# A change to a kernel

A Trainium2 kernel in raw Bass. Each change is traced through the code before it is run; then its result is given, and at the end why.

## The inputs

From the reference program:

~~~python
D_MODEL = 1024
BATCH = 1
SEQ = 512
DEPTH = 2
CHUNK = 64
Q_BLOCK = 128
N_HEADS = 8
QK_NOPE_DIM = 128
QK_ROPE_DIM = 64
V_HEAD_DIM = 128
Q_LORA_RANK = 512
KV_LORA_RANK = 256
ROPE_THETA = 10000.0
MAX_POS_OFFSET = 16384
CONV_WIDTH = 3
D_FF = ((8 * D_MODEL // 3 + 255) // 256) * 256
RMS_EPS = 1e-6
N_MLA_LAYERS = (DEPTH + 1) // 2
N_CONV_LAYERS = DEPTH // 2
MLA_IN_DIM = Q_LORA_RANK + KV_LORA_RANK + QK_ROPE_DIM
kernel_name = "hybrid_mla_shortconv_swiglu_trunk"
_drawn_inputs = setup_inputs
def setup_inputs(seed: int = 0) -> dict:
    key = jax.random.key(seed)
    ks = jax.random.split(key, 24)
    def w(k, shape, fan_in):
        return jax.random.normal(k, shape, jnp.float32) * (fan_in ** -0.5)
    def gain(k, shape):
        return 1.0 + 0.05 * jax.random.normal(k, shape, jnp.float32)
    x = jax.random.normal(ks[0], (BATCH, SEQ, D_MODEL), jnp.float32)
    offset = jax.random.randint(ks[1], (BATCH, 1), 0, MAX_POS_OFFSET, dtype=jnp.int32)
    positions = (offset + jnp.arange(SEQ, dtype=jnp.int32)[None, :]).astype(jnp.int32)
    L_a, L_b = N_MLA_LAYERS, N_CONV_LAYERS
    return {
        "x": x,
        "positions": positions,
        "mla_norm": gain(ks[2], (L_a, D_MODEL)),
        "mla_w_in": w(ks[3], (L_a, D_MODEL, MLA_IN_DIM), D_MODEL),
        "mla_g_cq": gain(ks[4], (L_a, Q_LORA_RANK)),
        "mla_g_ckv": gain(ks[5], (L_a, KV_LORA_RANK)),
        "mla_w_uq": w(ks[6], (L_a, Q_LORA_RANK, N_HEADS * (QK_NOPE_DIM + QK_ROPE_DIM)), Q_LORA_RANK),
        "mla_w_ukv": w(ks[7], (L_a, KV_LORA_RANK, N_HEADS * (QK_NOPE_DIM + V_HEAD_DIM)), KV_LORA_RANK),
        "mla_w_o": w(ks[8], (L_a, N_HEADS * V_HEAD_DIM, D_MODEL), N_HEADS * V_HEAD_DIM),
        "conv_norm": gain(ks[9], (L_b, D_MODEL)),
        "conv_w_in": w(ks[10], (L_b, D_MODEL, 3 * D_MODEL), D_MODEL),
        "conv_w": w(ks[11], (L_b, CONV_WIDTH, D_MODEL), CONV_WIDTH),
        "conv_w_out": w(ks[12], (L_b, D_MODEL, D_MODEL), D_MODEL),
        "ffn_norm": gain(ks[13], (DEPTH, D_MODEL)),
        "ffn_w_gate": w(ks[14], (DEPTH, D_MODEL, D_FF), D_MODEL),
        "ffn_w_up": w(ks[15], (DEPTH, D_MODEL, D_FF), D_MODEL),
        "ffn_w_down": w(ks[16], (DEPTH, D_FF, D_MODEL), D_FF),
        "final_norm": gain(ks[17], (D_MODEL,)),
    }
def setup_inputs(seed=0):
    import zlib
    import numpy as np
    out = dict(_drawn_inputs(seed))
    spreads = {}
    factors = {'mla_norm': 3.256,
     'mla_g_cq': 5.611,
     'mla_g_ckv': 3.639,
     'ffn_norm': 3.196,
     'conv_norm': 4.398}
    for name, (base, spread) in spreads.items():
        noise = np.random.default_rng([zlib.crc32(name.encode()), seed]).standard_normal(out[name].shape)
        drawn = base * np.exp(spread * noise) if base else spread * noise
        out[name] = __import__('jax').numpy.asarray(drawn.astype(out[name].dtype))
    for name, factor in factors.items():
        out[name] = (out[name] * factor).astype(out[name].dtype)
    return out
~~~

## The kernel

This version passes the check below. Parts that the changes do not touch are left out, as marked.

~~~python
from collections import Counter
from contextlib import ExitStack, contextmanager
import math
import numpy as np
import concourse.bass as bass
from concourse import mybir
F32 = mybir.dt.float32
F32R = mybir.dt.float32r
I32 = mybir.dt.int32
ALU = mybir.AluOpType
ACT = mybir.ActivationFunctionType
AX_X = mybir.AxisListType.X
ds = bass.ds
P = 128
SEQ = 512
TOK = SEQ // P
D = 1024
KD = D // P
HEADS, NOPE, ROPE, VDIM = 8, 128, 64, 128
QRANK, KVRANK = 512, 256
KQ, KKV = QRANK // P, KVRANK // P
D_FF = (8 * D // 3 + 255) // 256 * 256
KF = D_FF // P
CONV = 3
EPS = 1e-6
SCALE = 1.0 / math.sqrt(NOPE + ROPE)
HALF = ROPE // 2
SLOT = KD * 2 * P
PAIRS = HEADS // 2
DOWN_K = [range(0, 8), range(8, 16), range(16, KF)]
UQ_N = KQ * 2 * (NOPE + ROPE)
UKV_N = KKV * 2 * (NOPE + VDIM)
KR_N = KD * 2 * ROPE
DOWN_N = [len(ks) * 2 * P for ks in DOWN_K]
DOWN_AHEAD = (DOWN_N * 3)[2:8]
VEC_ROWS = [("mla_norm", KD), ("mla_g_cq", KQ), ("mla_g_ckv", KKV), ("ffn_norm0", KD), ("conv_norm", KD),
            ("ffn_norm1", KD), ("final_norm", KD), ("conv_w", CONV * KD)]
VEC = {}
for _name, _rows in VEC_ROWS:
    VEC[_name] = sum(r for _, r in VEC_ROWS[:len(VEC)])
N_VEC = sum(r for _, r in VEC_ROWS)
FREQ, SIGN, HALF_PI = N_VEC, N_VEC + 1, N_VEC + 2
PT_STEP = 3 * P
QN, QR = 0, 2 * SEQ
KN = QR + SEQ
VV = KN + 2 * SEQ
PT = [VV + TOK * 2 * VDIM, VV + TOK * 2 * VDIM + TOK * PT_STEP + P]
OO = PT[1] + TOK * PT_STEP + P
CKV = OO + (HEADS - KKV) * SEQ
MASK_Q = OO + HEADS * SEQ
MASK_K = MASK_Q + P
assert MASK_K + P <= KF * SEQ
PI_BELOW = 3.1415925
ROUND = 1.5 * 2.0 ** 23
MASKED = -float(2.0 ** 93)
Q_BANKS, K_BANKS, V_BANKS, TURNED, HEAD_BANKS = (4, 5, 6), (1, 2), (4, 5), (7, 0), (3, 7)
W_O_BANKS = ((4, 5), (1, 2))
ROUND_USES = dict(b0=6, b1=3, b2=3, b3=3, b4=2, b5=2, b6=1, b7=5)
PROB = [[h * 1280 + x for x in (0, 128, 384, 768)] for h in range(2)]
def two_pi_parts():
    rest, parts = 2 * math.pi, []
    for _ in range(2):
        exponent = math.floor(math.log2(rest))
        unit = 2.0 ** (exponent - 11)
        parts.append(math.floor(rest / unit) * unit)
        rest -= parts[-1]
    return parts + [rest]
class Tally:
    def __init__(self):
        self.base, self.here, self.per, self.i = Counter(), Counter(), {}, None
    def add(self, name, k=1):
        self.here[name] += k
        return self.now(name)
    def now(self, name):
        n = self.base[name] + self.here[name]
        per = self.per.get(name, 0)
        return n if self.i is None or not per else self.i * per + n
    @contextmanager
    def loop(self, engine, rounds, **per):
        self.base, self.here = self.base + self.here, Counter()
        with engine.Fori(0, rounds) as i:
            self.per, self.i = per, i
            yield i
            assert dict(+self.here) == per, (dict(self.here), per)
        self.base += Counter({k: v * rounds for k, v in per.items()})
        self.here, self.per, self.i = Counter(), {}, None
def wait(engine, semaphore, count):
    if not (isinstance(count, int) and count == 0):
        engine.wait_ge(semaphore, count)
def turned_view(t, h, qi):
    c0 = PT[h] + qi * P
    return t[:, c0:c0 + TOK * PT_STEP].rearrange("p (j c) -> p j c", j=TOK)[:, 0:qi + 1, 0:P]
def build(nc, xt, positions, vectors, weights_in, out):
    with ExitStack() as ctx:
        def sb(name, cols, dt=F32):
            return ctx.enter_context(nc.sbuf_tensor(name, [P, cols], dt))
        def sem(name):
            return ctx.enter_context(nc.semaphore(name))
        xT = sb("xT", KD * SEQ)
        a_hi, a_lo = sb("a_hi", KD * SEQ, F32R), sb("a_lo", KD * SEQ, F32R)
# ... lines 101 to 104 left out
        work = sb("work", 6 * SEQ)
        cos, sin = sb("cos", SEQ), sb("sin", SEQ)
        rstd = sb("rstd", SEQ)
        acc = sb("acc", SEQ)
        sq = sb("sq", SEQ)
        ident, ones = sb("ident", P), sb("ones", P)
        vec = sb("vec", N_VEC + 3)
        row_max, exp_bias, row_sum, row_inv = (sb(n, 8) for n in ("row_max", "exp_bias", "row_sum", "row_inv"))
        token_rms = sb("token_rms", TOK)
        query_scale = sb("query_scale", TOK)
        eps = sb("eps", 1)
        bank = [ctx.enter_context(nc.psum_tensor(f"bank{b}", [P, SEQ], F32)) for b in range(8)]
        A, MID = (a_hi, a_lo), (mid_hi, mid_lo)
        LATENT = tuple(t[:, CKV:CKV + KKV * SEQ] for t in MID)
        HEAD_OUT = tuple(t[:, OO:OO + HEADS * SEQ] for t in MID)
        def tile(t, m, n=SEQ):
            return t[:, m * SEQ:m * SEQ + n]
        def turned_bank(qi):
            return bank[TURNED[qi % 2]][:, 0:(qi + 1) * P].rearrange("p (j c) -> p j c", c=P)
        x_loaded = [sem(f"x_loaded{j}") for j in range(KD // 2)]
        positions_loaded, vectors_loaded = sem("positions_loaded"), sem("vectors_loaded")
# ... lines 126 to 129 left out
        drained = [sem(f"drained{b}") for b in range(8)]
        operand_ready = sem("operand_ready")
        hi_taken = sem("hi_taken")
        squares_added = sem("squares_added")
        stat_summed = sem("stat_summed")
        token_scales = sem("token_scales")
        rms_spread = sem("rms_spread")
        rms_done = sem("rms_done")
        silu_done = sem("silu_done")
        angles_ready, trig_done = sem("angles_ready"), sem("trig_done")
# ... lines 140 to 149 left out
        step = sem("step")
# ... lines 151 to 153 left out
        def _(sp):
            T = Tally()
            def load_x(j):
                sp.dma_start(xT[:, 2 * j * SEQ:2 * (j + 1) * SEQ].rearrange("p (t s) -> p t s", t=2),
                             xt[2 * j * P:2 * (j + 1) * P, :].rearrange("(t p) s -> p t s", p=P)).then_inc(x_loaded[j], 16)
            def load(s, c, n=SLOT):
                wait(sp, w_split[s], T.add(f"slot{s}") - 1)
                sp.dma_start(raw[s][:, 0:n].rearrange("p (o n) -> p o n", o=1),
                             weights_in[ds(c, 1), :, 0:n].rearrange("o p n -> p o n")).then_inc(raw_loaded[s], 16)
            def loads(c0, rounds, sizes):
                per = len(sizes)
                with T.loop(sp, rounds, slot0=per // 2, slot1=per // 2) as i:
                    for k, n in enumerate(sizes):
                        load(k % 2, i * per + (c0 + k), n)
                return c0 + rounds * per
# ... lines 169 to 191 left out
            def do(instruction):
                instruction.then_inc(own, 1)
                n[0] += 1
                pool.wait_ge(own, n[0])
# ... lines 196 to 211 left out
        def _(pe):
            T = Tally()
            def open_bank(b):
                wait(pe, drained[b], T.add(f"b{b}") - 1)
            def taken(b):
                pe.wait_ge(drained[b], T.now(f"b{b}"))
            def product(o, lhs, rhs, start, stop):
                pe.matmul(o, lhs[0], rhs[0], start=start, stop=False, skip_group_check=True)
                pe.matmul(o, lhs[0], rhs[1], start=False, stop=False, skip_group_check=True)
                return pe.matmul(o, lhs[1], rhs[0], start=False, stop=stop, skip_group_check=True)
            def slot(s, c0):
                return w_hi[s][:, c0:c0 + P], w_lo[s][:, c0:c0 + P]
            def operand(buf, k):
                return tile(buf[0], k), tile(buf[1], k)
            def chunk(s, banks, buf, ks=range(KD), first=True, last=True, ready=None):
                pe.wait_ge(w_split[s], T.add(f"slot{s}"))
                if first:
                    for b in banks:
                        open_bank(b)
                k_tiles(s, banks, buf, ks, first, last, ready).then_inc(chunk_done[s], 1)
# ... lines 232 to 239 left out
            def stat(b, tiles):
                pe.wait_ge(squares_added, T.add("squares", tiles))
                open_bank(b)
                pe.matmul(bank[b][:, :], ones[:, :], acc[:, :], start=True, stop=True).then_inc(stat_summed, 1)
            def token_stat(b, tiles):
                pe.wait_ge(squares_added, T.add("squares", tiles))
# ... lines 246 to 257 left out
            def keys(s):
                for h, b in enumerate(K_BANKS):
                    open_bank(b)
                    for k in range(KKV):
                        mm = product(bank[b][:, :], slot(s, (k * 4 + h) * P), operand(LATENT, k), k == 0, k == KKV - 1)
                mm.then_inc(keys_done, 1)
            def values(s):
                for j in range(TOK):
                    b = V_BANKS[j // 2]
                    if j % 2 == 0:
                        open_bank(b)
                    for k in range(KKV):
                        c = tuple(t[:, k * SEQ + j * P:k * SEQ + (j + 1) * P] for t in LATENT)
                        wv = tuple(t[:, (k * 4 + 2) * P:(k * 4 + 4) * P] for t in (w_hi[s], w_lo[s]))
                        mm = product(bank[b][:, j % 2 * 2 * VDIM:(j % 2 + 1) * 2 * VDIM], c, wv, k == 0, k == KKV - 1)
                mm.then_inc(chunk_done[s], 1)
            def scores():
                queries = [T.now("b4") - 1, T.now("b5") - 1]
                pe.wait_ge(rope_ready, T.add("rope"))
                for h in range(2):
# ... lines 278 to 281 left out
                    for qi in range(TOK):
                        L = (qi + 1) * P
# ... lines 284 to 354 left out
            def two_pairs(buf, ready=None):
                with T.loop(pe, 2, slot0=1, slot1=1, b0=1, b1=1, b2=1, b3=1):
                    chunk(0, [0, 1], buf, ready=ready)
                    chunk(1, [2, 3], buf)
            def ffn(made):
                chunk(0, [0, 1], A, ready=made)
                stat(4, KD)
                chunk(1, [2, 3], A)
                with T.loop(pe, KF // 2 - 1, slot0=1, slot1=1, b0=1, b1=1, b2=1, b3=1):
                    chunk(0, [0, 1], A)
                    chunk(1, [2, 3], A)
                made += KD
                with T.loop(pe, 2, slot0=3, slot1=3, b4=1, b5=1, b6=1, b7=1):
                    for c in range(6):
                        pair = c // 3
                        chunk(c % 2, [4 + 2 * pair, 5 + 2 * pair], MID, DOWN_K[c % 3], c % 3 == 0, c % 3 == 2,
                              ready=made if pair == 0 else None)
                return made + KF
# ... lines 373 to 386 left out
        def _(act):
            T = Tally()
            def split(s, n=SLOT):
                k = T.add(f"slot{s}")
                act.wait_ge(raw_loaded[s], k * 16)
                wait(act, chunk_done[s], k - 1)
                act.activation(w_hi[s][:, 0:n], raw[s][:, 0:n], ACT.Copy).then_inc(hi_split[s], 1)
            def rms(b, width):
                act.wait_ge(stat_summed, T.add("stat"))
                act.activation(bank[b][:, :], bank[b][:, :], ACT.Sqrt, bias=eps[:, 0:1], scale=1.0 / width).then_inc(rms_done, 1)
            def token_rms_of(b, width):
                act.wait_ge(stat_summed, T.add("stat"))
                act.activation(token_rms[:, :], bank[b][:, 0:TOK], ACT.Sqrt, bias=eps[:, 0:1], scale=1.0 / width).then_inc(drained[b], 1)
            def take(dst, src):
                act.activation(dst, src, ACT.Copy).then_inc(hi_taken, 1)
            T.add("b1")
            split(0)
            split(1)
            act.wait_ge(vectors_loaded, 16)
            act.wait_ge(angles_ready, 1)
            act.activation(sin[:, :], tile(work, 0), ACT.Sin, scale=vec[:, SIGN:SIGN + 1]).then_inc(trig_done, 1)
            act.activation(tile(work, 1), tile(work, 0), ACT.Abs).then_inc(trig_done, 1)
            act.wait_ge(trig_done, 2)
            act.activation(cos[:, :], tile(work, 1), ACT.Sin, bias=vec[:, HALF_PI:HALF_PI + 1], scale=-1.0).then_inc(trig_done, 1)
            act.wait_ge(ones_made, 1)
            split(0)
            rms(7, D)
            split(1, KR_N)
            rms(6, KVRANK)
            split(0, UKV_N)
            split(1, UQ_N)
            def keys():
                act.wait_ge(keys_done, T.add("keys"))
                for h, b in enumerate(K_BANKS):
                    take(tile(mid_hi[:, KN:], h), bank[b][:, :])
            def queries(s):
                act.wait_ge(chunk_done[s], T.now(f"slot{s}"))
                for h in range(2):
                    take(tile(mid_hi[:, QN:], h), bank[Q_BANKS[h]][:, :])
            def values(s):
                act.wait_ge(chunk_done[s], T.now(f"slot{s}"))
                for h, b in enumerate(V_BANKS):
                    take(tile(mid_hi[:, VV:], h), bank[b][:, :])
            def exps(h):
                for qi in range(TOK):
                    act.wait_ge(max_ready, T.add("max"))
                    k, L = h * TOK + qi, (qi + 1) * P
                    act.activation(work[:, PROB[h][qi]:PROB[h][qi] + L], bank[qi][:, 0:L], ACT.Exp, bias=exp_bias[:, k:k + 1],
                                   scale=query_scale[:, qi:qi + 1], accum_out=row_sum[:, k:k + 1]).then_inc(drained[qi], 1)
            def turned():
                for h in range(2):
                    for qi in range(TOK):
                        act.wait_ge(probs_turned, T.add("turned"))
                        take(turned_view(mid_hi, h, qi), turned_bank(qi))
            keys()
            T.add("b1")
            token_rms_of(6, QRANK)
            queries(1)
            values(0)
            with T.loop(act, PAIRS - 1, slot0=1, slot1=1, keys=1, max=8, turned=8, b1=3):
                exps(0)
                split(0, UQ_N)
                exps(1)
                split(1, UKV_N)
                queries(0)
                turned()
                keys()
                values(1)
                T.add("b1", 3)
            exps(0)
            split(0)
            exps(1)
            split(1)
            turned()
            T.add("b1", 2)
            def stream(rounds, sizes, **drains):
                per = len(sizes)
                with T.loop(act, rounds, slot0=per // 2, slot1=per // 2, **drains):
                    for c, n in enumerate(sizes):
                        split(c % 2, n)
                    T.add("b1", drains.get("b1", 0))
            def silus():
                act.wait_ge(drained[1], T.add("b1"))
                for b in range(2):
                    act.activation(tile(work, 2 + b), tile(work, b), ACT.Silu).then_inc(silu_done, 1)
            def ffn(last):
                split(0)
                rms(4, D)
                silus()
                split(1)
                with T.loop(act, KF // 2 - 1, slot0=1, slot1=1, b1=1):
                    split(0)
                    silus()
                    split(1)
                if last:
                    for c in range(10):
                        split(c % 2, DOWN_AHEAD[c % 6])
                else:
                    stream(2, DOWN_AHEAD)
            stream(2, [SLOT] * 2, b1=1)
            ffn(False)
            for c in range(12):
                split(c % 2)
                if c == 0:
                    rms(6, D)
            T.add("b1", 4)
            stream(2, [SLOT] * 2, b1=1)
            ffn(True)
            token_rms_of(0, D)
        @block.vector
        def _(v):
            T = Tally()
            def do(instruction):
                instruction.then_inc(step, 1)
                T.add("step")
            def settle():
                v.wait_ge(step, T.now("step"))
            def drain(b, instruction):
                instruction.then_inc(drained[b], 1)
                T.add(f"b{b}")
            def ready(instruction):
                instruction.then_inc(operand_ready, 1)
                T.add("operand")
            def all_ready():
                v.wait_ge(operand_ready, T.now("operand"))
            def landed(*banks):
                for b in banks:
                    v.wait_ge(drained[b], T.now(f"b{b}"))
            def done(s):
                v.wait_ge(chunk_done[s], T.now(f"slot{s}"))
            def split(s, n=SLOT):
                v.wait_ge(hi_split[s], T.add(f"slot{s}"))
                v.tensor_tensor(w_lo[s][:, 0:n], raw[s][:, 0:n], w_hi[s][:, 0:n], ALU.subtract).then_inc(w_split[s], 1)
            def gain(name, m):
                return vec[:, ds(m + VEC[name], 1)] if not isinstance(m, int) else vec[:, VEC[name] + m:VEC[name] + m + 1]
            def at(t, m):
                return t[:, ds(m * SEQ, SEQ)]
            def normed(name, ms):
                for m in ms:
                    do(v.tensor_scalar(at(a_hi, m), at(xT, m), gain(name, m), None, ALU.mult))
                settle()
                for m in ms:
                    ready(v.scalar_tensor_tensor(at(a_lo, m), at(xT, m), gain(name, m), at(a_hi, m).bitcast(F32),
                                                 ALU.mult, ALU.subtract))
            def clear_acc():
                do(v.memset(acc[:, :], 0.0))
                settle()
            def squares(tiles):
                for t in tiles:
                    wait(v, squares_added, T.now("squares"))
                    do(v.tensor_tensor(sq[:, :], t, t, ALU.mult))
                    settle()
                    v.tensor_tensor(acc[:, :], acc[:, :], sq[:, :], ALU.add).then_inc(squares_added, 1)
                    T.add("squares")
            def inverse_rms(b, dst=None):
                v.wait_ge(rms_done, T.add("rms"))
                if dst is None:
                    do(v.reciprocal(bank[b][:, :], bank[b][:, :]))
                    settle()
                else:
                    drain(b, v.reciprocal(dst[:, :], bank[b][:, :]))
                    landed(b)
            def scaled(m, b):
                drain(b, v.tensor_tensor(tile(work, m), bank[b][:, :], rstd[:, :], ALU.mult))
            def lo(dst, src, hi):
                return v.tensor_tensor(dst, src, hi, ALU.subtract)
            def rotate(dst, tmp, src, b=None):
                do(v.tensor_tensor(dst, src, cos[:, :], ALU.mult))
                for g in range(4):
                    to, of = slice(HALF * g, HALF * (g + 1)), slice(HALF * (g ^ 1), HALF * ((g ^ 1) + 1))
                    part = v.tensor_tensor(tmp[to, :], src[of, :], sin[of, :], ALU.mult)
                    if g == 3 and b is not None:
                        drain(b, part)
                        landed(b)
                    else:
                        do(part)
                settle()
                do(v.tensor_tensor(dst, dst, tmp, ALU.add))
                settle()
# ... lines 566 to 569 left out
            v.memset(mask_q[:, P // 2:P], 0.0)
            v.memset(mask_k[:, 0:P // 2], 0.0)
            v.memset(mask_k[:, P // 2:P], MASKED).then_inc(masks_made, 1)
            v.wait_ge(vectors_loaded, 16)
            for j in range(KD // 2):
                v.wait_ge(x_loaded[j], 16)
                normed("mla_norm", [2 * j, 2 * j + 1])
                if j == 0:
                    split(0)
            split(1)
            clear_acc()
            squares([tile(xT, m) for m in range(KD)])
            v.wait_ge(trig_done, 3)
            inverse_rms(7, rstd)
            done(0)
            scaled(4, 0)
            scaled(5, 1)
            split(0)
            landed(0, 1)
            clear_acc()
            squares([tile(work, KQ + m) for m in range(KKV)])
            done(1)
            scaled(0, 2)
            scaled(1, 3)
            split(1, KR_N)
            inverse_rms(6)
            for t in range(KKV):
                c = tile(work, KQ + t)
# ... lines 598 to 601 left out
                    drain(6, ins)
            settle()
            landed(6)
            for t in range(KKV):
                do(v.tensor_copy(tile(LATENT[0], t), tile(work, KQ + t)))
            settle()
            for t in range(KKV):
                ready(lo(tile(LATENT[1], t), tile(work, KQ + t), tile(LATENT[0], t)))
            clear_acc()
            landed(2, 3)
            squares([tile(work, m) for m in range(2)])
            done(0)
            scaled(2, 4)
            scaled(3, 5)
            split(0, UKV_N)
            landed(4, 5)
            squares([tile(work, m) for m in range(2, KQ)])
            done(1)
            for t in range(KQ):
                do(v.tensor_scalar(tile(a_hi, t), tile(work, t), gain("mla_g_cq", t), None, ALU.mult))
# ... lines 622 to 624 left out
            split(1, UQ_N)
            def taken():
                v.wait_ge(hi_taken, T.add("taken"))
            def keys():
                for h, b in enumerate(K_BANKS):
                    taken()
                    drain(b, lo(tile(mid_lo[:, KN:], h), bank[b][:, :], tile(mid_hi[:, KN:], h)))
            def queries():
                for h in range(2):
                    b = Q_BANKS[h]
                    taken()
                    drain(b, lo(tile(mid_lo[:, QN:], h), bank[b][:, :], tile(mid_hi[:, QN:], h)))
            def rotary_queries():
                dst = tile(work, 5)
                rotate(dst, sq[:, :], bank[Q_BANKS[2]][:, :], b=Q_BANKS[2])
                do(v.tensor_copy(tile(mid_hi[:, QR:], 0), dst))
                settle()
                lo(tile(mid_lo[:, QR:], 0), dst, tile(mid_hi[:, QR:], 0)).then_inc(rope_ready, 1)
                T.add("rope")
            def values():
                for h, b in enumerate(V_BANKS):
                    taken()
                    drain(b, lo(tile(mid_lo[:, VV:], h), bank[b][:, :], tile(mid_hi[:, VV:], h)))
            def row_maxima(h):
                for qi in range(TOK):
                    k, L = h * TOK + qi, (qi + 1) * P
                    v.wait_ge(scores_done, T.add("scores"))
                    do(v.tensor_reduce(row_max[:, k:k + 1], bank[qi][:, 0:L], AX_X, ALU.max))
                    settle()
                    v.tensor_scalar(exp_bias[:, k:k + 1], row_max[:, k:k + 1], query_scale[:, qi:qi + 1], -1.0,
                                    ALU.mult, ALU.mult).then_inc(max_ready, 1)
            def normalised(h):
                for qi in range(TOK):
                    k, p0 = h * TOK + qi, PROB[h][qi]
                    v.wait_ge(drained[qi], T.add(f"b{qi}"))
                    do(v.reciprocal(row_inv[:, k:k + 1], row_sum[:, k:k + 1]))
                    settle()
                    pr = work[:, p0:p0 + (qi + 1) * P]
                    v.tensor_scalar(pr, pr, row_inv[:, k:k + 1], None, ALU.mult).then_inc(probs_ready, 1)
            def turned():
                for h in range(2):
                    for qi in range(TOK):
                        taken()
                        drain(TURNED[qi % 2], lo(turned_view(mid_lo, h, qi), turned_bank(qi), turned_view(mid_hi, h, qi)))
            def heads(o):
                for h, b in enumerate(HEAD_BANKS):
                    v.wait_ge(head_done, T.add("heads"))
                    do(v.tensor_copy(HEAD_OUT[0][:, ds(o + h * SEQ, SEQ)], bank[b][:, :]))
                settle()
# ... lines 674 to 679 left out
            landed(0)
            rotate(tile(work, 1), tile(work, 2), tile(work, 0))
            for h in range(2):
                own_half, other = slice(h * ROPE, (h + 1) * ROPE), slice((1 - h) * ROPE, (2 - h) * ROPE)
                hi_t, lo_t = tile(a_hi, KQ + KKV + h), tile(a_lo, KQ + KKV + h)
                do(v.memset(hi_t[other, :].bitcast(F32), 0.0))
                do(v.memset(lo_t[other, :].bitcast(F32), 0.0))
                do(v.tensor_copy(hi_t[own_half, :], tile(work, 1)[own_half, :]))
            settle()
            for h in range(2):
                own_half = slice(h * ROPE, (h + 1) * ROPE)
                ins = lo(tile(a_lo, KQ + KKV + h)[own_half, :], tile(work, 1)[own_half, :], tile(a_hi, KQ + KKV + h)[own_half, :])
                if h == 0:
                    do(ins)
                else:
                    ready(ins)
            all_ready()
            v.wait_ge(drained[6], T.add("b6"))
            do(v.reciprocal(query_scale[:, :], token_rms[:, :]))
            settle()
            do(v.tensor_scalar(query_scale[:, :], query_scale[:, :], SCALE, None, ALU.mult))
            queries()
            rotary_queries()
            values()
            settle()
            with T.loop(v, PAIRS - 1, slot0=1, slot1=1, taken=14, step=24, scores=8, heads=2, rope=1, **ROUND_USES) as i:
                row_maxima(0)
                normalised(0)
                split(0, UQ_N)
# ... lines 709 to 713 left out
                keys()
                v.wait_ge(rope_ready, T.now("rope"))
                done(0)
                rotary_queries()
# ... lines 718 to 727 left out
            def residual(banks, ms, name):
                for b, m in zip(banks, ms):
                    drain(b, v.tensor_tensor(at(xT, m), bank[b][:, :], at(xT, m), ALU.add))
                landed(*banks)
                if name:
                    normed(name, ms)
                squares([at(xT, m) for m in ms])
            def two_pairs(name):
                with T.loop(v, 2, slot0=1, slot1=1, b0=1, b1=1, b2=1, b3=1, step=8, squares=4, operand=4) as i:
                    for s in range(2):
                        done(s)
                        residual([2 * s, 2 * s + 1], [i * 4 + (2 * s + k) for k in range(2)], name)
                        split(s)
            def ffn_round(f, first=False):
                done(0)
                all_ready()
# ... lines 744 to 760 left out
            def inner_operands(f, w):
                for b in range(2):
                    do(v.tensor_copy(at(mid_hi, f + b), tile(work, w + b)))
                settle()
                for b in range(2):
                    ready(lo(at(mid_lo, f + b), tile(work, w + b), at(mid_hi, f + b)))
            def ffn(name):
                ffn_round(0, first=True)
                with T.loop(v, KF // 2 - 1, slot0=1, slot1=1, b0=1, b1=1, b2=1, b3=1, step=4, silu=2, operand=2) as i:
                    ffn_round(i * 2 + 2)
                def down_round(m, last):
                    for c in range(6):
                        if c % 3 == 2:
                            pair = c // 3
                            done(c % 2)
                            residual([4 + 2 * pair, 5 + 2 * pair], [m + (2 * pair + k) for k in range(2)], name)
                        if not (last and c >= 4):
                            split(c % 2, DOWN_AHEAD[c])
                if name:
                    with T.loop(v, 2, slot0=3, slot1=3, b4=1, b5=1, b6=1, b7=1, step=8, squares=4, operand=4) as i:
                        down_round(i * 4, False)
                else:
                    down_round(0, False)
                    down_round(4, True)
# ... lines 785 to 790 left out
            for c in range(12):
# ... lines 792 to 794 left out
                if c == 0:
                    inverse_rms(6, rstd)
                    clear_acc()
                scaled(2 * part, 2 * part)
                scaled(2 * part + 1, 2 * part + 1)
                split(c % 2)
                if part < 2:
                    continue
                landed(0, 1, 2, 3, 4, 5)
                B, u, y = ([tile(work, w + b) for b in range(2)] for w in (0, 4, 2))
                tap = [[vec[:, VEC["conv_w"] + t * KD + m + b:VEC["conv_w"] + t * KD + m + b + 1] for b in range(2)] for t in range(CONV)]
                for b in range(2):
                    do(v.tensor_tensor(u[b], y[b], u[b], ALU.mult))
                settle()
                for b in range(2):
                    do(v.tensor_scalar(y[b], u[b], tap[CONV - 1][b], None, ALU.mult))
                for back in range(1, CONV):
                    settle()
                    for b in range(2):
                        do(v.scalar_tensor_tensor(y[b][:, back:], u[b][:, 0:SEQ - back], tap[CONV - 1 - back][b], y[b][:, back:],
                                                  ALU.mult, ALU.add))
                settle()
                for b in range(2):
                    do(v.tensor_tensor(B[b], B[b], y[b], ALU.mult))
                settle()
                inner_operands(m, 0)
            two_pairs("ffn_norm1")
            ffn(None)
            v.wait_ge(ident_made, 1)
            v.wait_ge(drained[0], T.add("b0"))
            do(v.reciprocal(query_scale[:, :], token_rms[:, :]))
            settle()
            for j in range(TOK):
# ... lines 828 to 830 left out
                else:
                    ins.then_inc(token_scales, 1)
            v.wait_ge(rms_spread, 1)
            for m in range(KD):
                v.scalar_tensor_tensor(tile(xT, m), tile(xT, m), gain("final_norm", m), bank[1][:, :], ALU.mult, ALU.mult).then_inc(y_ready, 1)
def columns(w, cols):
    return w.reshape(-1, P, w.shape[1])[:, :, cols].transpose(1, 0, 2).reshape(P, -1)
def weight_stream(w):
    def span(c0, n=2 * P):
        return list(range(c0, c0 + n))
    w_in, uq, ukv = w["mla_w_in"][0], w["mla_w_uq"][0], w["mla_w_ukv"][0]
    yield columns(w_in, span(QRANK))
    yield columns(w_in, span(0))
    yield columns(w_in, span(2 * P))
    yield columns(w_in, span(QRANK + KVRANK, ROPE) * 2)
    def pair(weight, h, parts):
        return columns(weight, [c for at, n in parts for g in (h, h + 1) for c in span(g * sum(n for _, n in parts) + at, n)])
    queries = [pair(uq, h, ((0, NOPE), (NOPE, ROPE))) for h in range(0, HEADS, 2)]
    latents = [pair(ukv, h, ((0, NOPE), (NOPE, VDIM))) for h in range(0, HEADS, 2)]
    yield from (latents[0], queries[0])
    for q, kv in zip(queries[1:], latents[1:]):
# ... lines 852 to 867 left out
def kernel(**inputs):
# ... lines 869 to 871 left out
    chunks = list(weight_stream(w))
# ... lines 873 to 875 left out
    rows = [w["mla_norm"], w["mla_g_cq"], w["mla_g_ckv"], w["ffn_norm"][0:1], w["conv_norm"], w["ffn_norm"][1:2],
            w["final_norm"][None], w["conv_w"][0]]
    freq = np.float32(1) / np.power(10000.0, np.arange(0, ROPE, 2) / ROPE).astype(np.float32)
    constants = np.stack([np.tile(freq, P // HALF), np.tile(np.repeat([1, -1], HALF), P // ROPE), np.full(P, math.pi / 2)])
    constants = constants.astype(np.float32)
    vectors = np.concatenate([r.reshape(-1, P) for r in rows] + [constants]).T
    arrays = {
# ... lines 883 to 888 left out
    args = {n: nc.dram_tensor(n, a.shape, mybir.dt.from_np(a.dtype), kind="ExternalInput").ap() for n, a in arrays.items()}
    out = nc.dram_tensor("out", (D, SEQ), F32, kind="ExternalOutput").ap()
# ... lines 891 to 894 left out
~~~

## The check

Each version is built for the chip and then run in the instruction-level simulator with its race detector on. The run must end, and the outputs must be finite and agree with the reference within bounds. A version can fail by a data race, a semaphore race, a deadlock, NaN or inf, wrong values, a read of memory that it has not written, or a refusal by the build. The simulator fills memory that was never written with NaN and refuses most reads of bytes that still belong to an earlier tile.

## Change 1, to the kernel above

~~~diff
--- before.py
+++ after.py
@@ -39,7 +39,8 @@
 for _name, _rows in VEC_ROWS:
     VEC[_name] = sum(r for _, r in VEC_ROWS[:len(VEC)])
 N_VEC = sum(r for _, r in VEC_ROWS)
-FREQ, SIGN, HALF_PI = N_VEC, N_VEC + 1, N_VEC + 2
+FREQ, SIGN, HALF_PI, HEAD_MASK = N_VEC, N_VEC + 1, N_VEC + 2, N_VEC + 3
+N_COLS = N_VEC + 5
 PT_STEP = 3 * P
 QN, QR = 0, 2 * SEQ
 KN = QR + SEQ
@@ -54,7 +55,7 @@
 ROUND = 1.5 * 2.0 ** 23
 MASKED = -float(2.0 ** 93)
 Q_BANKS, K_BANKS, V_BANKS, TURNED, HEAD_BANKS = (4, 5, 6), (1, 2), (4, 5), (7, 0), (3, 7)
-W_O_BANKS = ((4, 5), (1, 2))
+W_O_BANKS, DOWN_BANKS, CONV_OUT_BANKS = ((4, 5), (1, 2)), ((4, 5), (6, 7)), ((0, 1), (2, 3))
 ROUND_USES = dict(b0=6, b1=3, b2=3, b3=3, b4=2, b5=2, b6=1, b7=5)
 PROB = [[h * 1280 + x for x in (0, 128, 384, 768)] for h in range(2)]
 def two_pi_parts():
@@ -108,7 +109,7 @@
         acc = sb("acc", SEQ)
         sq = sb("sq", SEQ)
         ident, ones = sb("ident", P), sb("ones", P)
-        vec = sb("vec", N_VEC + 3)
+        vec = sb("vec", N_COLS)
         row_max, exp_bias, row_sum, row_inv = (sb(n, 8) for n in ("row_max", "exp_bias", "row_sum", "row_inv"))
         token_rms = sb("token_rms", TOK)
         query_scale = sb("query_scale", TOK)
@@ -117,8 +118,11 @@
         A, MID = (a_hi, a_lo), (mid_hi, mid_lo)
         LATENT = tuple(t[:, CKV:CKV + KKV * SEQ] for t in MID)
         HEAD_OUT = tuple(t[:, OO:OO + HEADS * SEQ] for t in MID)
+        X_SQUARES = (sq, cos, sin)
         def tile(t, m, n=SEQ):
             return t[:, m * SEQ:m * SEQ + n]
+        def tap(t, m):
+            return vec[:, VEC["conv_w"] + t * KD + m:VEC["conv_w"] + t * KD + m + 1]
         def turned_bank(qi):
             return bank[TURNED[qi % 2]][:, 0:(qi + 1) * P].rearrange("p (j c) -> p j c", c=P)
         x_loaded = [sem(f"x_loaded{j}") for j in range(KD // 2)]
@@ -130,6 +134,8 @@
         drained = [sem(f"drained{b}") for b in range(8)]
         operand_ready = sem("operand_ready")
         hi_taken = sem("hi_taken")
+        squared = sem("squared")
+        taps_started = sem("taps_started")
         squares_added = sem("squares_added")
         stat_summed = sem("stat_summed")
         token_scales = sem("token_scales")
@@ -399,8 +405,23 @@
                 act.activation(token_rms[:, :], bank[b][:, 0:TOK], ACT.Sqrt, bias=eps[:, 0:1], scale=1.0 / width).then_inc(drained[b], 1)
             def take(dst, src):
                 act.activation(dst, src, ACT.Copy).then_inc(hi_taken, 1)
-            T.add("b1")
+            def square(src, dst, ring):
+                wait(act, squares_added, max(0, T.add("squares") - ring))
+                act.activation(dst, src, ACT.Square).then_inc(squared, 1)
+            def banks_used(uses):
+                for b, n in uses.items():
+                    T.add(b, n)
+            def square_drained(b, src, dst, ring):
+                act.wait_ge(drained[b], T.add(f"b{b}"))
+                square(src, dst, ring)
+            def square_x(j):
+                act.wait_ge(x_loaded[j], 16)
+                for m in (2 * j, 2 * j + 1):
+                    square(tile(xT, m), X_SQUARES[m % 3][:, :], 3)
+            square_x(0)
             split(0)
+            for j in range(1, KD // 2):
+                square_x(j)
             split(1)
             act.wait_ge(vectors_loaded, 16)
             act.wait_ge(angles_ready, 1)
@@ -409,12 +430,18 @@
             act.wait_ge(trig_done, 2)
             act.activation(cos[:, :], tile(work, 1), ACT.Sin, bias=vec[:, HALF_PI:HALF_PI + 1], scale=-1.0).then_inc(trig_done, 1)
             act.wait_ge(ones_made, 1)
+            rms(7, D)
             split(0)
-            rms(7, D)
+            for b in range(2):
+                square_drained(b, tile(work, KQ + b), sq[:, :], 1)
             split(1, KR_N)
             rms(6, KVRANK)
-            split(0, UKV_N)
+            for m in range(KQ):
+                square_drained(2 + m, tile(work, m), sq[:, :], 1)
+                if m == 1:
+                    split(0, UKV_N)
             split(1, UQ_N)
+            banks_used(dict(b0=1, b6=1, b7=1))
             def keys():
                 act.wait_ge(keys_done, T.add("keys"))
                 for h, b in enumerate(K_BANKS):
@@ -439,11 +466,11 @@
                         act.wait_ge(probs_turned, T.add("turned"))
                         take(turned_view(mid_hi, h, qi), turned_bank(qi))
             keys()
-            T.add("b1")
             token_rms_of(6, QRANK)
             queries(1)
             values(0)
-            with T.loop(act, PAIRS - 1, slot0=1, slot1=1, keys=1, max=8, turned=8, b1=3):
+            banks_used(dict(b1=1, b2=1, b4=2, b5=2, b6=2))
+            with T.loop(act, PAIRS - 1, slot0=1, slot1=1, keys=1, max=8, turned=8, **ROUND_USES):
                 exps(0)
                 split(0, UQ_N)
                 exps(1)
@@ -452,19 +479,22 @@
                 turned()
                 keys()
                 values(1)
-                T.add("b1", 3)
+                banks_used(ROUND_USES)
             exps(0)
             split(0)
             exps(1)
             split(1)
             turned()
-            T.add("b1", 2)
-            def stream(rounds, sizes, **drains):
-                per = len(sizes)
-                with T.loop(act, rounds, slot0=per // 2, slot1=per // 2, **drains):
-                    for c, n in enumerate(sizes):
-                        split(c % 2, n)
-                    T.add("b1", drains.get("b1", 0))
+            banks_used(dict(b0=6, b1=2, b2=2, b3=3, b7=5))
+            def residuals(banks, per, sizes, last=False):
+                chunks = KD // 2 * per
+                for c in range(chunks):
+                    pair = c // per
+                    if c % per == per - 1:
+                        for h, b in enumerate(banks[pair % len(banks)]):
+                            square_drained(b, tile(xT, 2 * pair + h), tile(work, 4 + h), 2)
+                    if not last or c < chunks - 2:
+                        split(c % 2, sizes[c % len(sizes)])
             def silus():
                 act.wait_ge(drained[1], T.add("b1"))
                 for b in range(2):
@@ -478,19 +508,21 @@
                     split(0)
                     silus()
                     split(1)
-                if last:
-                    for c in range(10):
-                        split(c % 2, DOWN_AHEAD[c % 6])
-                else:
-                    stream(2, DOWN_AHEAD)
-            stream(2, [SLOT] * 2, b1=1)
+                banks_used(dict(b0=KF // 2, b2=KF // 2, b3=KF // 2, b4=1))
+                residuals(DOWN_BANKS, 3, DOWN_AHEAD, last)
+            residuals(W_O_BANKS, 1, [SLOT])
             ffn(False)
             for c in range(12):
+                if c % 3 == 2:
+                    for b in range(2):
+                        act.wait_ge(drained[4 + b], T.add(f"b{4 + b}"))
+                        act.activation(tile(work, 2 + b), tile(work, 4 + b), ACT.Copy,
+                                       scale=tap(CONV - 1, c // 3 * 2 + b)).then_inc(taps_started, 1)
                 split(c % 2)
                 if c == 0:
                     rms(6, D)
-            T.add("b1", 4)
-            stream(2, [SLOT] * 2, b1=1)
+            banks_used(dict(b0=4, b1=4, b2=4, b3=4, b6=1))
+            residuals(CONV_OUT_BANKS, 1, [SLOT])
             ffn(True)
             token_rms_of(0, D)
         @block.vector
@@ -529,15 +561,14 @@
                     ready(v.scalar_tensor_tensor(at(a_lo, m), at(xT, m), gain(name, m), at(a_hi, m).bitcast(F32),
                                                  ALU.mult, ALU.subtract))
             def clear_acc():
+                wait(v, squares_added, T.now("squares"))
                 do(v.memset(acc[:, :], 0.0))
                 settle()
-            def squares(tiles):
-                for t in tiles:
+            def add_squares(buffers):
+                for buf in buffers:
                     wait(v, squares_added, T.now("squares"))
-                    do(v.tensor_tensor(sq[:, :], t, t, ALU.mult))
-                    settle()
-                    v.tensor_tensor(acc[:, :], acc[:, :], sq[:, :], ALU.add).then_inc(squares_added, 1)
-                    T.add("squares")
+                    v.wait_ge(squared, T.add("squares"))
+                    v.tensor_tensor(acc[:, :], acc[:, :], buf, ALU.add).then_inc(squares_added, 1)
             def inverse_rms(b, dst=None):
                 v.wait_ge(rms_done, T.add("rms"))
                 if dst is None:
@@ -552,10 +583,9 @@
                 return v.tensor_tensor(dst, src, hi, ALU.subtract)
             def rotate(dst, tmp, src, b=None):
                 do(v.tensor_tensor(dst, src, cos[:, :], ALU.mult))
-                for g in range(4):
-                    to, of = slice(HALF * g, HALF * (g + 1)), slice(HALF * (g ^ 1), HALF * ((g ^ 1) + 1))
+                for to, of in ((slice(0, ROPE), slice(ROPE, P)), (slice(ROPE, P), slice(0, ROPE))):
                     part = v.tensor_tensor(tmp[to, :], src[of, :], sin[of, :], ALU.mult)
-                    if g == 3 and b is not None:
+                    if to.start and b is not None:
                         drain(b, part)
                         landed(b)
                     else:
@@ -570,28 +600,26 @@
             v.memset(mask_q[:, P // 2:P], 0.0)
             v.memset(mask_k[:, 0:P // 2], 0.0)
             v.memset(mask_k[:, P // 2:P], MASKED).then_inc(masks_made, 1)
+            clear_acc()
             v.wait_ge(vectors_loaded, 16)
             for j in range(KD // 2):
                 v.wait_ge(x_loaded[j], 16)
                 normed("mla_norm", [2 * j, 2 * j + 1])
                 if j == 0:
                     split(0)
+                add_squares([X_SQUARES[m % 3][:, :] for m in (2 * j, 2 * j + 1)])
             split(1)
-            clear_acc()
-            squares([tile(xT, m) for m in range(KD)])
-            v.wait_ge(trig_done, 3)
             inverse_rms(7, rstd)
             done(0)
             scaled(4, 0)
             scaled(5, 1)
+            clear_acc()
+            add_squares([sq[:, :]] * KKV)
             split(0)
-            landed(0, 1)
-            clear_acc()
-            squares([tile(work, KQ + m) for m in range(KKV)])
+            v.wait_ge(trig_done, 3)
             done(1)
             scaled(0, 2)
             scaled(1, 3)
-            split(1, KR_N)
             inverse_rms(6)
             for t in range(KKV):
                 c = tile(work, KQ + t)
@@ -602,20 +630,19 @@
                     drain(6, ins)
             settle()
             landed(6)
+            clear_acc()
+            add_squares([sq[:, :]] * 2)
+            split(1, KR_N)
             for t in range(KKV):
                 do(v.tensor_copy(tile(LATENT[0], t), tile(work, KQ + t)))
             settle()
             for t in range(KKV):
                 ready(lo(tile(LATENT[1], t), tile(work, KQ + t), tile(LATENT[0], t)))
-            clear_acc()
-            landed(2, 3)
-            squares([tile(work, m) for m in range(2)])
             done(0)
             scaled(2, 4)
             scaled(3, 5)
+            add_squares([sq[:, :]] * 2)
             split(0, UKV_N)
-            landed(4, 5)
-            squares([tile(work, m) for m in range(2, KQ)])
             done(1)
             for t in range(KQ):
                 do(v.tensor_scalar(tile(a_hi, t), tile(work, t), gain("mla_g_cq", t), None, ALU.mult))
@@ -680,15 +707,13 @@
             landed(0)
             rotate(tile(work, 1), tile(work, 2), tile(work, 0))
             for h in range(2):
-                own_half, other = slice(h * ROPE, (h + 1) * ROPE), slice((1 - h) * ROPE, (2 - h) * ROPE)
-                hi_t, lo_t = tile(a_hi, KQ + KKV + h), tile(a_lo, KQ + KKV + h)
-                do(v.memset(hi_t[other, :].bitcast(F32), 0.0))
-                do(v.memset(lo_t[other, :].bitcast(F32), 0.0))
-                do(v.tensor_copy(hi_t[own_half, :], tile(work, 1)[own_half, :]))
+                own_dims = vec[:, HEAD_MASK + h:HEAD_MASK + h + 1]
+                do(v.tensor_scalar(tile(a_hi, KQ + KKV + h), tile(work, 1), own_dims, None, ALU.mult))
             settle()
             for h in range(2):
-                own_half = slice(h * ROPE, (h + 1) * ROPE)
-                ins = lo(tile(a_lo, KQ + KKV + h)[own_half, :], tile(work, 1)[own_half, :], tile(a_hi, KQ + KKV + h)[own_half, :])
+                own_dims = vec[:, HEAD_MASK + h:HEAD_MASK + h + 1]
+                ins = v.scalar_tensor_tensor(tile(a_lo, KQ + KKV + h), tile(work, 1), own_dims,
+                                             tile(a_hi, KQ + KKV + h).bitcast(F32), ALU.mult, ALU.subtract)
                 if h == 0:
                     do(ins)
                 else:
@@ -702,7 +727,7 @@
             rotary_queries()
             values()
             settle()
-            with T.loop(v, PAIRS - 1, slot0=1, slot1=1, taken=14, step=24, scores=8, heads=2, rope=1, **ROUND_USES) as i:
+            with T.loop(v, PAIRS - 1, slot0=1, slot1=1, taken=14, step=22, scores=8, heads=2, rope=1, **ROUND_USES) as i:
                 row_maxima(0)
                 normalised(0)
                 split(0, UQ_N)
@@ -731,9 +756,9 @@
                 landed(*banks)
                 if name:
                     normed(name, ms)
-                squares([at(xT, m) for m in ms])
+                add_squares([tile(work, 4), tile(work, 5)])
             def two_pairs(name):
-                with T.loop(v, 2, slot0=1, slot1=1, b0=1, b1=1, b2=1, b3=1, step=8, squares=4, operand=4) as i:
+                with T.loop(v, 2, slot0=1, slot1=1, b0=1, b1=1, b2=1, b3=1, step=4, squares=4, operand=4) as i:
                     for s in range(2):
                         done(s)
                         residual([2 * s, 2 * s + 1], [i * 4 + (2 * s + k) for k in range(2)], name)
@@ -777,7 +802,7 @@
                         if not (last and c >= 4):
                             split(c % 2, DOWN_AHEAD[c])
                 if name:
-                    with T.loop(v, 2, slot0=3, slot1=3, b4=1, b5=1, b6=1, b7=1, step=8, squares=4, operand=4) as i:
+                    with T.loop(v, 2, slot0=3, slot1=3, b4=1, b5=1, b6=1, b7=1, step=4, squares=4, operand=4) as i:
                         down_round(i * 4, False)
                 else:
                     down_round(0, False)
@@ -795,29 +820,33 @@
                 if c == 0:
                     inverse_rms(6, rstd)
                     clear_acc()
-                scaled(2 * part, 2 * part)
-                scaled(2 * part + 1, 2 * part + 1)
-                split(c % 2)
+                B, y, u = ([tile(work, w + b) for b in range(2)] for w in (0, 2, 4))
+                if part < 2:
+                    scaled(2 * part, 2 * part)
+                    scaled(2 * part + 1, 2 * part + 1)
+                    split(c % 2)
+                if part == 1:
+                    landed(2, 3)
+                    for b in range(2):
+                        do(v.tensor_tensor(y[b], y[b], rstd[:, :], ALU.mult))
+                    settle()
                 if part < 2:
                     continue
-                landed(0, 1, 2, 3, 4, 5)
-                B, u, y = ([tile(work, w + b) for b in range(2)] for w in (0, 4, 2))
-                tap = [[vec[:, VEC["conv_w"] + t * KD + m + b:VEC["conv_w"] + t * KD + m + b + 1] for b in range(2)] for t in range(CONV)]
                 for b in range(2):
-                    do(v.tensor_tensor(u[b], y[b], u[b], ALU.mult))
-                settle()
+                    drain(4 + b, v.tensor_tensor(u[b], bank[4 + b][:, :], y[b], ALU.mult))
+                landed(0, 1, 4, 5)
                 for b in range(2):
-                    do(v.tensor_scalar(y[b], u[b], tap[CONV - 1][b], None, ALU.mult))
-                for back in range(1, CONV):
-                    settle()
-                    for b in range(2):
-                        do(v.scalar_tensor_tensor(y[b][:, back:], u[b][:, 0:SEQ - back], tap[CONV - 1 - back][b], y[b][:, back:],
-                                                  ALU.mult, ALU.add))
+                    v.wait_ge(taps_started, m + b + 1)
+                    do(v.scalar_tensor_tensor(y[b][:, 1:], u[b][:, 0:SEQ - 1], tap(CONV - 2, m + b), y[b][:, 1:], ALU.mult, ALU.add))
+                settle()
+                for b in range(2):
+                    do(v.scalar_tensor_tensor(y[b][:, 2:], u[b][:, 0:SEQ - 2], tap(CONV - 3, m + b), y[b][:, 2:], ALU.mult, ALU.add))
                 settle()
                 for b in range(2):
                     do(v.tensor_tensor(B[b], B[b], y[b], ALU.mult))
                 settle()
                 inner_operands(m, 0)
+                split(c % 2)
             two_pairs("ffn_norm1")
             ffn(None)
             v.wait_ge(ident_made, 1)
@@ -842,10 +871,11 @@
     yield columns(w_in, span(QRANK))
     yield columns(w_in, span(0))
     yield columns(w_in, span(2 * P))
-    yield columns(w_in, span(QRANK + KVRANK, ROPE) * 2)
+    rotary = QRANK + KVRANK
+    yield columns(w_in, span(rotary, HALF) * 2 + span(rotary + HALF, HALF) * 2)
     def pair(weight, h, parts):
         return columns(weight, [c for at, n in parts for g in (h, h + 1) for c in span(g * sum(n for _, n in parts) + at, n)])
-    queries = [pair(uq, h, ((0, NOPE), (NOPE, ROPE))) for h in range(0, HEADS, 2)]
+    queries = [pair(uq, h, ((0, NOPE), (NOPE, HALF), (NOPE + HALF, HALF))) for h in range(0, HEADS, 2)]
     latents = [pair(ukv, h, ((0, NOPE), (NOPE, VDIM))) for h in range(0, HEADS, 2)]
     yield from (latents[0], queries[0])
     for q, kv in zip(queries[1:], latents[1:]):
@@ -876,7 +906,8 @@
     rows = [w["mla_norm"], w["mla_g_cq"], w["mla_g_ckv"], w["ffn_norm"][0:1], w["conv_norm"], w["ffn_norm"][1:2],
             w["final_norm"][None], w["conv_w"][0]]
     freq = np.float32(1) / np.power(10000.0, np.arange(0, ROPE, 2) / ROPE).astype(np.float32)
-    constants = np.stack([np.tile(freq, P // HALF), np.tile(np.repeat([1, -1], HALF), P // ROPE), np.full(P, math.pi / 2)])
+    constants = np.stack([np.tile(freq, P // HALF), np.repeat([1, -1], P // 2), np.full(P, math.pi / 2),
+                          np.tile(np.repeat([1, 0], HALF), 2), np.tile(np.repeat([0, 1], HALF), 2)])
     constants = constants.astype(np.float32)
     vectors = np.concatenate([r.reshape(-1, P) for r in rows] + [constants]).T
     arrays = {
~~~

### Trace

**Step 1. The hunks in order.**
- Constants: adds `HEAD_MASK`, `N_COLS` (`vec` grows by two columns), `DOWN_BANKS` and `CONV_OUT_BANKS`.
- Buffers and semaphores: `X_SQUARES = (sq, cos, sin)`, helper `tap`, semaphores `squared` and `taps_started`.
- ScalarE prologue: `square`, `square_drained`, `square_x`. Eight squares of `xT` go into the ring sq, cos, sin. `rms(7, D)` moves ahead of the third split, and six squares of latents go into `sq`.
- ScalarE later: bank tallies through `banks_used`, `residuals` replacing `stream`, and tap starts in the convolution.
- VectorE helpers: `clear_acc` gains a wait, `squares` becomes `add_squares`, `rotate` does two halves.
- VectorE prologue: adds move into the x loop and the `trig_done` wait moves later.
- Rotary key: a masked multiply replaces partition halves. Step counts drop 24→22 and 8→4.
- Convolution: `u` is multiplied straight out of banks 4 and 5, and the first tap comes from ScalarE.
- Host: rotary columns regrouped, constants extended.

**Step 2. The ring of x squares.** ScalarE runs `wait(act, squares_added, max(0, T.add("squares") - ring))` with ring 3. For m=0, 1, 2 the wait is for 0 and is skipped. For m=3 it is 1, which protects `sq`. For m=5 it is 3, which protects `sin` from its m=2 use. For m=7 it is 5, which protects `cos` from its m=4 use.
VectorE adds m only after `v.wait_ge(squared, T.add("squares"))`, which is m+1. So each square is written before it is added, and each reuse inside the ring follows the previous add.
No cycle arises: `square_x(0)` and `split(0)` precede the later squares, and VectorE's `split(0)` at j=0 needs only `hi_split[0]`.

**Step 3. What follows the last squares?** The final uses are m=5 in `sin` (5 % 3 = 2), m=6 in `sq` and m=7 in `cos` (7 % 3 = 1). Then ScalarE runs `split(1)`, `act.wait_ge(vectors_loaded, 16)`, `act.wait_ge(angles_ready, 1)` and `act.activation(sin[:, :], tile(work, 0), ACT.Sin, ...)`.
Is VectorE's read of `sin` for m=5 finished by then? That requires `squares_added` of at least 6. The greatest value ScalarE has waited for is 5, at m=7.
`split(1)` waits only for `raw_loaded[1]` at 16; its `chunk_done` wait is for k−1 = 0 and is skipped. `vectors_loaded` counts a load that the first normalisation on VectorE itself awaits, so it precedes the adds.
The suspicion stands for `sin` unless `angles_ready` carries the ordering.

**Step 4. Can `angles_ready` carry it?** Its producer is not printed. VectorE's printed prologue from the mask memsets through the adds does not increment it, and the unseen VectorE lines stand before those memsets, hence before all eight adds. The other candidate is another engine, whose code the diff does not alter.
In the unchanged version `squares_added` first moved after VectorE's `split(1)`, and the angles had no evident use for it. No printed edge links angles to the adds.

**Step 5. The same question for `cos`.** After Sin, ScalarE does Abs into `work` tile 1, waits `trig_done` for 2, which are its own two increments, and writes `cos` with `act.activation(cos[:, :], tile(work, 1), ACT.Sin, ...)`.
VectorE reads `cos` for m=7 in `acc + buf`, its last add at j=3. That comes after `x_loaded[3]`, two multiplies, a settle and two more operations. ScalarE would need `squares_added >= 8` and has only 5.
The first later wait implying all eight is `rms(7, D)`, through `stat_summed` and the eight-tile `stat`, but it is issued after the write to `cos`. The moved `v.wait_ge(trig_done, 3)` is on VectorE after the adds and protects the later trigonometric reads, not these earlier ones.
The engines run independently unless a semaphore links them, as the Trainium skill's architecture overview states. So the `cos` read and write are unordered, as are the `sin` pair. If ScalarE gets ahead, the sum takes a cosine instead of a square.

**Step 6. Latent squares.** For b=0, 1, `square_drained` waits `drained[b]` at 1, which `scaled(4, 0)` and `scaled(5, 1)` increment after writing `work` 4 and 5. With ring 1, counts 9 to 14 wait for 8 to 13 adds. `sq` is therefore free at each write, which closes this by the wait in `square`.
`clear_acc` follows `inverse_rms(7)`, so TensorE has read `acc` before the memset. The second clear follows `inverse_rms(6)` in the same way.
`scaled(0, 2)` overwrites `work` 0, the angles, after `trig_done` 3.

**Step 7. Moved `rms(7, D)`.** Could it deadlock ahead of `split(0)`? VectorE already passes `inverse_rms(7, rstd)` before its second `split(0)`, so the third weight chunk could never precede that statistic. The move puts only ScalarE's part of that split behind the statistic, and adds no cycle.

**Step 8. Rotary halves.** The rows become head 0 first half, head 1 first half, then the second halves. `to` 0:64 takes `of` 64:128, both inputs start at partition 64, and the sign −1 occupies the upper 64. The two masks select rows 0–31 with 64–95, and 32–63 with 96–127, agreeing with the regrouped columns.
One rotation with a bank previously made three `do` parts and now makes one, so 24−2 = 22. Each residual loses two square steps, so 8−4 = 4 per two residuals.

**Step 9. Bank tallies and residuals.** Before head rounds ScalarE has b1=1 from the square, then 1 from keys, giving 2 as before; three rounds add 9, then 2.
Residual squares use `work` 4 and 5 with ring 2, so each buffer waits for the add two places earlier. ScalarE unrolls four pairs where VectorE loops, and the squares total 8 on both.

**Step 10. Convolution.** VectorE writes `u` from the bank and `y`, then drains 4+b. ScalarE waits that drain before overwriting `y` with the scaled `u`, and VectorE waits `taps_started` at m+b+1: 1 and 2 first, 7 and 8 last. The taps are ordered both ways. A per-partition scale on ScalarE is a legal operand.

**Step 11. Weighing.** The trigonometric writes to `sin` and `cos` reuse the ring without waiting for the last adds. Their want of ordering holds on every schedule, and it arises in the prologue before anything else of note. Wrong sums are only possible if the timing turns out badly, so they rank lower. Hidden angle code supplying an edge is the remaining doubt. The forecast is a data race on `sin` or `cos` between ScalarE and VectorE.

Verdict before the run: it fails with a data race (chance of passing: 8 in 100).

### Result

The version failed with a data race.

~~~text
RaceCondition: Single-core race (core 0)
WRITE(sin) without proper synchronization with prior op READ(sin) which is DVE instruction #26, but this WRITE is only synchronized with DVE instructions through #25.
Prior Instruction I-3724 : DVE TensorTensor wait:S[squared]>=6 out=[dt.float32@acc_set:[[512, 128], [1, 512]]] in=[dt.float32@acc_set:[[512, 128], [1, 512]], dt.float32@sin_set:[[512, 128], [1, 512]]] op=AluOpType.add  update:S[squares_added]++1
Current Instruction I-3197 : ACT Activation wait:S[angles_ready]>=1 out=[dt.float32@sin_set:[[512, 128], [1, 512]]] in=[dt.float32@work_set:[[3072, 128], [1, 512]], 0, dt.float32@vec_set+71:[[75, 128], [1, 1]], 0] func=ActivationFunctionType.Sin  update:S[trig_done]++1
~~~

## Trying a fix

Step 3 found this fault. The message's DVE add waiting `squared` at 6 is m=5; synchronization through #25 stops at the fifth add, and ACT's write of `sin` passes it. A repair needs a wait for all eight adds before `Sin`, which also covers `cos` from step 5.

~~~diff
--- before.py
+++ after.py
@@ -426,4 +426,5 @@
             act.wait_ge(vectors_loaded, 16)
             act.wait_ge(angles_ready, 1)
+            act.wait_ge(squares_added, T.now("squares"))
             act.activation(sin[:, :], tile(work, 0), ACT.Sin, scale=vec[:, SIGN:SIGN + 1]).then_inc(trig_done, 1)
             act.activation(tile(work, 1), tile(work, 0), ACT.Abs).then_inc(trig_done, 1)
~~~

`T.now("squares")` is 8 there, so both trigonometric writes follow VectorE's reads of `sin` and `cos`. The adds need only the x and vector loads, the eight earlier squares and the first split of slot 0, all issued before the new wait, so no cycle arises. Later counts by VectorE come after the counted ones. The remaining risk is a fault further on, in the latent squares, residuals or convolution, which the early stop hid; the printed waits there appear complete. Chance of passing: 84 in 100.

The patched version passed the check.

The run confirms that the added wait ends the race and that no later fault stops this check; the patched version was not run on a chip. The patch cures the fault. "A repair needs a wait for all eight adds before `Sin`" asks too much: `sin` needs six adds, and eight are needed only before the write of `cos`. A wait for six before `Sin` and one for eight before the write of `cos` would order both pairs too. The claim that no cycle arises rested in part on the VectorE lines left out before the mask memsets. The run ended, so those lines wait for nothing that ScalarE signals only after the new wait.

## Why change 1 failed

The deciding rule is that a write must wait for earlier readers on another engine. The Trainium skill's architecture overview calls unsynchronised concurrent access to the same memory a real hazard.

Before the change the same `ACT.Sin` line was safe because `squares` used only `sq` and `acc`, so `sin` and `cos` held no squares. On a chip the sum could take sines in place of squares; that was not run.

The trace in hindsight. The forecast was right, and step 3 decided it with the count of adds that `sin` needs against the count ScalarE had waited for. Recounted and holding: the ring waits in step 2, the latent counts in step 6, the step counts in step 8, the tally of `b1` in step 9 and the `taps_started` counts in step 10.

Step 4 rested on unprinted angle code; the message settles that `angles_ready` gave no edge to the sixth add. Step 5's second pair, `cos`, is not named by the message, so its report was not seen. The patched version closes both, since `T.now("squares")` is 8 there and ScalarE writes `cos` after `sin`.

To carry over. When buffers are borrowed as a ring before their real use, check that the first real write waits for the last reader of each buffer. The ring's own wait leaves the final uses, here three, uncovered.
